# A change to a kernel

A Trainium2 kernel in raw Bass. Each change is traced through the code before it is run; then its result is given, and at the end why.

## The inputs

From the reference program:

~~~python
D_MODEL = 1024
BATCH = 1
SEQ = 256
DEPTH = 1
GRID_W = 64
CTX_LEN = 256
N_MOD = 6
EPS = 1e-6
F_GROUPS = 8
F_GROUP_DIM = 128
F_WIDTH = F_GROUPS * F_GROUP_DIM
D_INNER = 2 * D_MODEL
HEAD_DIM = 64
N_HEADS = D_INNER // HEAD_DIM
N_GROUPS = 4
HEADS_PER_GROUP = N_HEADS // N_GROUPS
D_STATE = 128
BC_WIDTH = N_GROUPS * D_STATE
CONV_K = 5
CHUNK = 128
N_EXPERTS = 32
TOP_K = 4
D_FF = D_MODEL
SWIGLU_LIMIT = 7.0
SWIGLU_ALPHA = 1.702
MOE_BLOCK = 128
OFF_X = 0
OFF_BF = OFF_X + D_INNER
OFF_BB = OFF_BF + BC_WIDTH
OFF_DT = OFF_BB + BC_WIDTH
OFF_CF = OFF_DT + 2 * N_HEADS
OFF_CB = OFF_CF + BC_WIDTH
OFF_Z = OFF_CB + BC_WIDTH
OFF_F = OFF_Z + D_INNER
OFF_GF = OFF_F + F_WIDTH
OFF_GS = OFF_GF + D_MODEL
IN_COLS = OFF_GS + D_MODEL
XB_CH = OFF_DT
CONV_CH = XB_CH + 2 * BC_WIDTH
DEPTH_2 = 2
GROUP = D_MODEL // N_GROUPS
CHUNK_2 = 64
HGRN_HEADS = 4
GLA_HEADS = 4
GLA_KEY = GROUP // (2 * GLA_HEADS)
GLA_GATE_RANK = 16
GLA_GATE_NORM = 16.0
RWKV_HEADS = 4
RWKV_DECAY_RANK = 64
def setup_inputs(seed=0):
    out = dict(first_inputs(seed))
    for name, value in second_inputs(seed + 1).items():
        if name != "x":
            out[name + "_2"] = value
    return out
def setup_inputs(seed=0):
    import zlib
    import numpy as np
    out = dict(_drawn_inputs(seed))
    spreads = {}
    factors = {'ctx': 2.69,
     'c_ctx': 2.869,
     'conv_b': 4.05,
     'ssd_norm_w': 2.67,
     'b_router': 3.187,
     'b_gate_up': 8.0,
     'b_down': 6.454,
     'ln1_g_2': 2.701,
     'ln2_g_2': 3.417,
     'ln2_b_2': 3.505,
     'hgrn_lb_logits_2': 5.695,
     'hgrn_norm_g_2': 22.452,
     'gla_gate_b_2': 7.056,
     'gla_norm_g_2': 23.291,
     'rwkv_w2_2': 7.322,
     'rwkv_a0_2': 6.337,
     'rwkv_k_k_2': 26.453,
     'rwkv_k_a_2': 7.441,
     'rwkv_r_k_2': 5.085,
     'rwkv_lnx_g_2': 22.822,
     'rwkv_lnx_b_2': 31.46,
     'rwkv_v0_2': 8.0,
     'rwkv_v1_2': 3.509,
     'rwkv_v2_2': 3.426}
    for name, (base, spread) in spreads.items():
        noise = np.random.default_rng([zlib.crc32(name.encode()), seed]).standard_normal(out[name].shape)
        drawn = base * np.exp(spread * noise) if base else spread * noise
        out[name] = jnp.asarray(drawn.astype(out[name].dtype))
    for name, factor in factors.items():
        out[name] = (out[name] * factor).astype(out[name].dtype)
    return out
~~~

## The kernel

This version passes the check below. Parts that the changes do not touch are left out, as marked.

~~~python
import concourse.bass as bass
from concourse import mybir
from contextlib import ExitStack
import numpy as np
F32 = mybir.dt.float32
ALU = mybir.AluOpType
ACT = mybir.ActivationFunctionType
D = 1024
KT = D // 128
N = 256
NHEAD = 32
D_IN = 2048
XB = 3072
OFF_DT, OFF_CF, OFF_Z, OFF_F, OFF_GF, OFF_GS = 3072, 3136, 4160, 6208, 7232, 8256
# ... lines 15 to 27 left out
FILL, _at = {}, 0
for _n, _k in FILLS:
# ... lines 30 to 35 stand in the diff
        ("rwkv_k_k_2", 4), ("rwkv_k_a_2", 4), ("rwkv_r_k_2", 4), ("rwkv_lnx_g_2", 4), ("rwkv_lnx_b_2", 4),
        ("rwkv_v0_2", 2), ("mu0", 8), ("mu1", 8), ("mus", 2), ("hgrn_norm_g_2", 2), ("gla_norm_g_2", 2)]
COL, _at = {}, 0
for _n, _k in VECS:
    COL[_n] = _at
    _at += _k
NTAB = (_at + 127) // 128
# ... lines 43 to 79 left out
def vector_rows(a):
    def rows(ap):
# ... lines 82 to 85 left out
    def add(at, ap, lo=0):
# ... lines 87 to 98 left out
        elif name in ("hgrn_norm_g_2", "gla_norm_g_2"):
# ... lines 100 to 104 left out
class Visit:
# ... lines 106 to 109 left out
    def unit(self, j):
        n = self.base * 9 + 2 + 9 * self.s + j
        return n % 6, (n // 6 + 1) * 32 if self.i is None else self.i * 96 + (n // 6 + 1) * 32
# ... lines 113 to 125 left out
def build(nc, a, out, where1, where2):
    ctx = ExitStack()
    with ctx:
# ... lines 129 to 131 left out
        def S(name):
            if name not in sems:
                sems[name] = ctx.enter_context(nc.semaphore(name))
            return sems[name]
        P = [ctx.enter_context(nc.psum_tensor(f"P{i}", [128, 512], F32)) for i in range(8)]
# ... lines 137 to 144 left out
        def k1(n):
            at, w = where1[n]
            return C1[:, at:at + w]
        def reg(at, *dims):
            v = R[:, at:at + int(np.prod(dims))]
            if len(dims) == 2:
                v = v.rearrange("p (a b) -> p a b", a=dims[0])
            if len(dims) == 3:
                v = v.rearrange("p (a b c) -> p a b c", a=dims[0], b=dims[1])
            return v
        hT = reg(0, KT, 2 * N)
        XT = reg(4096, 4, D_IN)
        BT = reg(12288, 4, 1024)
# ... lines 158 to 164 stand in the diff
        csil = reg(SCR + 2064, 2, 512)
        xload = reg(12288, 4, D)
        vload = reg(20480, NTAB, 128)
        modR = reg(24576, 2, 512)
        A1 = reg(SCR, 1024)
        EX = reg(SCR + 1024, 1024)
# ... lines 171 to 181 left out
        dtb = sb("dtb", [128, 64])
        n1s = sb("n1s", [128, 2 * KT])
# ... lines 184 to 197 stand in the diff
        sqb = reg(0, KT, N)
        WX = reg(2048, 6, 2048)
# ... lines 200 to 333 left out
        def proj(ap, c0, w):
            return [(w4(ap, 0, 512, c0, c0 + w), 4, w), (w4(ap, 512, 1024, c0, c0 + w), 4, w)]
        def down(ap, kt, n):
            out = [(w4(ap, 128 * kt, 128 * (kt + min(2, n)), 0, D), min(2, n), D)]
            if n > 2:
                out.append((w4(ap, 128 * (kt + 2), 128 * (kt + n), 0, D), n - 2, D))
            return out
        w_in = a["w_in"][0]
        xb_units = [proj(w_in, c0, 512) for c0 in (*range(0, XB, 512), OFF_CF, OFF_CF + 512)]
# ... lines 343 to 353 stand in the diff
            t0, t1 = CHUNKS2[c]
            return TILES2[t0][0], TILES2[t1 - 1][0] + TILES2[t1 - 1][1] - TILES2[t0][0]
# ... lines 356 to 363 stand in the diff
                     (f"gate{l}", 1), (f"vt{l}", 2), (f"gnA{l}", 1), (f"gnB{l}", 1), (f"sd{l}", 3),
                     (f"rot{l}", 2), (f"rv{l}", 1), (f"rs{l}", 4), (f"ro{l}", 1), (f"rnA{l}", 1), (f"rnB{l}", 1),
                     (f"out{l}", 4), (f"laA{l}", 1), (f"laB{l}", 1)]
            if l:
                jobs += [("rt1", 2), ("ht1", 4), ("rkn1", 1), ("xm", 8)]
            jobs += [(f"lbA{l}", 1), (f"lbB{l}", 1)]
        jobs += [("fin", 8)]
        START, at = {}, 0
        for name, k in jobs:
            START[name] = at
            at += k
# ... lines 375 to 380 stand in the diff
        def a_units(e):
            g, d = one_expert(a["w_gate_up"], e), one_expert(a["w_down"], e)
            return [proj(g, 512 * i, 512) for i in range(4)] + [down(d, 4 * i, 4) for i in range(2)]
# ... lines 384 to 388 left out
        def dense_halves(e):
# ... lines 390 to 392 left out
            for c0 in range(0, off, 256):
                w = min(256, off - c0)
# ... lines 395 to 401 stand in the diff
        def scalar(name, l):
            first = [x for x in ACTS if x not in ("lb_sig", "vm_sig")]
            return len(first) + ACTS.index(name) + 1 if l else first.index(name) + 1
        def mixed(name, l):
            return len(STEPS) * l + STEPS.index(name) + 1
# ... lines 407 to 451 left out
        def wait(eng, name, value):
            if not isinstance(value, int) or value > 0:
                eng.wait_ge(S(name), value)
        @block.sync
        def _(sp):
            cu = Count()
            def load(unit):
                slot = cu.n % 3
                if cu.n >= 3:
                    sp.wait_ge(S("unit_used"), cu.value(cu.n - 2))
# ... lines 462 to 470 left out
            def m_sweep(p):
                v0 = Visit(8 * p, None, 0)
                wait(sp, "m_pe", 88 * p)
                if p == 0:
                    sp.wait_ge(S("unit_used"), max(n for n in range(cu.n) if n % 3 == 0) + 1)
                m_load(v0, -2, 0, 0)
                if p == 0:
                    sp.wait_ge(S("unit_used"), max(n for n in range(cu.n) if n % 3 == 1) + 1)
                m_load(v0, -1, 1, 0)
                for x in visits8(sp, p):
                    e, first = x.expert(), x.i is None and x.s == 0
                    if first and p == 0:
                        sp.wait_ge(S("unit_used"), max(n for n in range(cu.n) if n % 3 == 2) + 1)
# ... lines 484 to 486 left out
                    if first and p == 0:
                        sp.wait_ge(S("mm_free"), START["out1"] + 4)
# ... lines 489 to 519 left out
            def a_sweep(p):
                v0 = Visit(NEXP * p, None, 0)
                wait(sp, "a_pool", v0.at(18, 0))
                if p == 0:
                    sp.wait_ge(S("unit_used"), cu.n - 2)
# ... lines 525 to 527 left out
                if p == 0:
                    sp.wait_ge(S("unit_used"), cu.n - 1)
                a_load(0, 1)
                if p == 0:
                    sp.wait_ge(S("unit_used"), cu.n)
# ... lines 533 to 578 left out
            sp.wait_ge(S("mm_free"), at)
# ... lines 580 to 582 left out
        def _(pe):
            cu, tick, ffc = Count(), Count(), Count()
            ident = k1("ident")
            def mm(out, lhsT, rhs, start=True, stop=True):
                return nc.tensor.matmul(out, lhsT, rhs, start=start, stop=stop, skip_group_check=True)
            def turn(out, in_):
                return nc.tensor.transpose(out, in_, ident[0:in_.shape[0], 0:in_.shape[0]])
            def unit():
                n = cu.n
                cu.n += 1
                extra = 0 if cu.i is None else cu.i * (cu.per // 3 * 32)
                pe.wait_ge(S(f"w_loaded{n % 3}"), extra + 32 * (n // 3 + 1))
                return n
            def wproj(n, w, k, c0, c1):
                return WS[:, 2 * (n % 3) + k // 4, (k % 4) * w + c0:(k % 4) * w + c1]
            def wdown(n, k, m):
                return WS[:, 2 * (n % 3) + k // 2, (k % 2) * D + 128 * m:(k % 2) * D + 128 * m + 128]
            def job(stage, i):
                n = START[stage] + i
                assert n == tick.n, (stage, i, n, tick.n)
# ... lines 603 to 609 stand in the diff
                return psum(stage, n)
# ... lines 611 to 615 left out
            def done(last):
                last.then_inc(S("mm_done"), 1)
            def unit_used():
                pe.wait_ge(S("mm_done"), tick.n)
                pe.sem_inc(S("unit_used"), 1)
            def empty_all():
                pe.wait_ge(S("mm_free"), tick.n)
# ... lines 623 to 628 left out
            def eight(stage, rhs):
                for u in range(2):
                    n = unit()
                    for j in range(4):
                        b = job(stage, 4 * u + j)
                        done(columns(b[:, 0:N], n, 512, 128 * j, 128 * j + 128, rhs))
                    unit_used()
# ... lines 636 to 640 left out
            def slices(stage, src, each):
# ... lines 642 to 644 left out
                pe.wait_ge(S("mm_free"), n - 3)
# ... lines 646 to 649 left out
            def squared(stage, src, n):
                slices(stage, src, lambda k: pe.wait_ge(S("squares"), KT * n + k + 1))
            pe.wait_ge(S("consts"), 16)
            pe.wait_ge(S("xin"), 32)
# ... lines 654 to 661 left out
            def mod_unit(u):
# ... lines 663 to 668 left out
                last.then_inc(S("unit_used"), 1)
# ... lines 670 to 694 left out
            def turn_tile(j):
                pe.wait_ge(S("conv_out"), j + 1)
                if j >= 2:
                    pe.wait_ge(S("turn_free"), j - 1)
# ... lines 699 to 701 left out
            for j in range(32):
# ... lines 703 to 714 left out
                done(last)
# ... lines 716 to 718 left out
                    turn_mod(3 + j // 4)
# ... lines 720 to 725 stand in the diff
            for c in range(4):
                for k in range(KT):
                    last = mm(b[:, 64 * c:64 * c + 64], hT[:, k, 128 * c:128 * c + 128], wproj(n, 64, k, 0, 64),
# ... lines 729 to 734 stand in the diff
                for q, (f, r) in enumerate((("TU", "TL"), ("SL", "SU"), ("ones", "ones"))):
# ... lines 736 to 741 stand in the diff
                d, step, c, g = SSD[i]
                tk = slice(128 * (c - 2), 128 * (c - 2) + 128)
                pe.wait_ge(S("A1_ready"), nx + 1)
                if nx:
                    pe.wait_ge(S("CB_ready"), nx)
                    pe.wait_ge(S("EX_ready"), nx)
                mm(P[4][:, 0:128], Bf[:, 4 * d + g, tk], Cf[:, 4 * d + g, tk])
                for h in range(8):
                    last = mm(P[5 + h // 4][:, 128 * (h % 4):128 * (h % 4) + 128], A1[:, 128 * h:128 * h + 128],
                              k1("TL" if d else "TU"))
                last.then_inc(S("seg_done"), 1)
# ... lines 753 to 773 stand in the diff
                        pe.wait_ge(S("dg_used"), nx)
                    for h in range(8):
# ... lines 776 to 803 stand in the diff
                        last = mm(acc(m), wdown(n, k, m), YT[:, 4 * u + k, :],
                                  u == 0 and k == 0 and m % 2 == 0, u == 3 and k == 3)
# ... lines 806 to 828 stand in the diff
            def router(i, ne, src):
                pe.wait_ge(S("router"), ROUTW[i])
                for c in range(2):
                    b = job(f"rt{i}", c)
# ... lines 833 to 1048 left out
                        pe.sem_inc(S("unit_used"), 1)
# ... lines 1050 to 1081 left out
                        pe.sem_inc(S("unit_used"), 1)
# ... lines 1083 to 1087 left out
                        pe.sem_inc(S("unit_used"), 1)
            def flat(x):
                return x.rearrange("p a b -> p (a b)")
            for l in range(2):
# ... lines 1092 to 1134 left out
                for i in range(8):
                    b = job(f"lm{l}", i)
                    h, q = i // 2, i % 2
                    hp, t, tk = slice(64 * (h % 2), 64 * (h % 2) + 64), h // 2, slice(128 * q, 128 * q + 128)
# ... lines 1139 to 1164 left out
                for c in range(4):
                    q, o = c // 2, slice(64 * (c % 2), 64 * (c % 2) + 64)
                    tk, n = slice(64 * c, 64 * c + 64), 4 * l + c
                    pe.wait_ge(S("S_ready"), 5 * l + c + 1)
                    fresh = True
                    for r in range(2):
                        for h in range(4):
                            hp, t, hv = slice(64 * (h % 2), 64 * (h % 2) + 64), h // 2, slice(64 * h, 64 * h + 64)
# ... lines 1173 to 1184 left out
                    for h in range(4):
                        hv = slice(64 * h, 64 * h + 64)
# ... lines 1187 to 1191 left out
                    for r in range(2):
                        for h in range(4):
                            hp, t, hv = slice(64 * (h % 2), 64 * (h % 2) + 64), h // 2, slice(64 * h, 64 * h + 64)
# ... lines 1195 to 1259 left out
                for h in range(8):
                    hp, hv = slice(64 * (h % 2), 64 * (h % 2) + 64), slice(64 * h, 64 * h + 64)
# ... lines 1262 to 1272 left out
                wo = [unit(), unit()]
# ... lines 1274 to 1294 left out
                for h in range(4):
                    hp, hv = slice(64 * (h % 2), 64 * (h % 2) + 64), slice(64 * h, 64 * h + 64)
# ... lines 1297 to 1346 left out
            def mark(ins, name):
                c = counts.setdefault(name, Count())
                c.n += 1
                ins.then_inc(S(name), 1)
                eng.wait_ge(S(name), c.value(c.n))
# ... lines 1352 to 1356 left out
        def _(dve):
# ... lines 1358 to 1362 left out
            def F(n, ins):
                ins.then_inc(S("mm_free"), 1)
                dve.wait_ge(S("mm_free"), n + 1)
            def ready(stage, i=0):
                n = START[stage] + i
                dve.wait_ge(S("mm_done"), n + 1)
                return n, psum(stage, n)
            def tt(out, a_, b_, op=ALU.mult):
                return v.tensor_tensor(out=out, in0=a_, in1=b_, op=op)
# ... lines 1372 to 1395 left out
            def mod_row(u):
                dve.wait_ge(S("unit_used"), u + 1 if u < 4 else 2 * u - 2)
# ... lines 1398 to 1420 left out
            for j in range(32 + 2):
                if j % 4 == 0 and j > 0:
                    mod_row(3 + j // 4)
                if j < 32:
                    sl = slice(0, 2) if j < 24 else slice(1, 2)
                    dve.wait_ge(S("mm_free"), START["xb"] + j + 1)
# ... lines 1427 to 1450 left out
                    mark(v.tensor_copy(dst, P[4 + i % 2][:, :].rearrange("p (c n) -> p c n", c=4)), "turn_free")
            mod_table(4, 12)
            dve.wait_ge(S("rows"), 48)
# ... lines 1454 to 1462 left out
            dve.wait_ge(S("mm_free"), START["seg"] + 4)
# ... lines 1464 to 1470 stand in the diff
                    dve.wait_ge(S("seg_done"), nx + 1)
                    mark(tt(CBm, P[4][:, 0:128], k1("TL" if d else "TU")), "CB_ready")
                    dve.wait_ge(S("EX_ready"), nx + 1)
                    if nx:
                        dve.wait_ge(S("dg_done"), nx)
                    mark(tt(MT.rearrange("p (h l) -> p h l", h=8), EX.rearrange("p (h l) -> p h l", h=8), over(8, CBm)),
                         "MT_ready")
                    dve.wait_ge(S("yo_done"), nx + 1)
                    mark(tt(YO.rearrange("p (h e) -> p h e", h=8), P[0][:, :].rearrange("p (h e) -> p h e", h=8),
                            ea[:, c, hs].unsqueeze(2).to_broadcast([128, 8, 64])), "yo_used")
                    V(tt(yg, yg, YO, ALU.add))
# ... lines 1482 to 1505 stand in the diff
            for i in range(8):
# ... lines 1507 to 1531 stand in the diff
                    mark(ins, "mix_step")
            for m in range(8):
                n, b = ready("wo", m)
# ... lines 1535 to 1613 left out
            def a_sweep(p):
                def step(ins, name, value):
# ... lines 1616 to 1629 left out
                if p == 0:
                    for name in ("a_u64f", "a_u32f", "a_t64c", "a_y64f", "a_y32f"):
                        dve.sem_inc(S(name), 1)
                    dve.wait_ge(S("mm_free"), START["xs"] + 16)
# ... lines 1634 to 1754 left out
            for l in range(2):
# ... lines 1756 to 1849 left out
                for lev in range(LEVELS + 1):
                    m = 2 * (LEVELS * l + lev)
                    for s_ in range(2):
                        four = slice(4 * s_, 4 * s_ + 4)
# ... lines 1854 to 2015 left out
        def _(act_):
            mark, note = marker(act_)
            roots = [0]
            def fn(out, in_, f, **kw):
                return nc.scalar.activation(out, in_, f, **kw)
            def A(ins):
                mark(ins, "act")
            def F(n, ins):
                ins.then_inc(S("mm_free"), 1)
                act_.wait_ge(S("mm_free"), n + 1)
            def ready(stage, i=0):
                n = START[stage] + i
                act_.wait_ge(S("mm_done"), n + 1)
                return n, psum(stage, n)
# ... lines 2030 to 2052 left out
            act_.dma_start(xload[:, 0:2, :], a["ctx"][0].rearrange("(c p) d -> p c d", p=128)).then_inc(S("xin"), 16)
            act_.dma_start(xload[:, 2:4, :], a["x"][0].rearrange("(c p) d -> p c d", p=128)).then_inc(S("xin"), 16)
# ... lines 2055 to 2060 left out
            for dst, src in ((dtb[:, :], a["dt_bias"]), (av, a["a_log"])):
                act_.dma_start(dst, src.rearrange("a b c -> a (b c)").to_broadcast([128, 64])).then_inc(S("rows"), 16)
            act_.dma_start(dskip, a["d_skip"].to_broadcast([128, 32])).then_inc(S("rows"), 16)
# ... lines 2064 to 2070 left out
            for j in range(33):
# ... lines 2072 to 2079 left out
                if j >= 1:
                    i = j - 1
                    act_.wait_ge(S("conv_done"), i + 1)
                    if i >= 2:
                        act_.wait_ge(S("turned"), min(i - 1, 24))
# ... lines 2085 to 2124 stand in the diff
            inverse_root(iv)
            shift(h2, h2, 0, lambda k: modT[:, 24 + k, 0:1], "h2_ready")
# ... lines 2127 to 2143 left out
            def a_sweep(p):
                def gate(x, n):
                    act_.wait_ge(S("a_gl64"), x.at(1, n + 1))
                    fn(sg64, gl64, ACT.Sigmoid, scale=1.702).then_inc(S("a_sg64"), 1)
                def gate_low(x, n):
                    act_.wait_ge(S("a_g32"), x.at(1, n + 1))
                    wait(act_, "a_act32", x.at(1, n))
                    fn(gl32[0:64, :], P[1][64:128, :], ACT.Copy).then_inc(S("a_shg"), 1)
                def gate_sig(x, n):
                    act_.wait_ge(S("a_gl32"), x.at(1, n + 1))
                    fn(sg32[0:64, :], gl32[0:64, :], ACT.Sigmoid, scale=1.702).then_inc(S("a_sg32"), 1)
                v0 = Visit(NEXP * p, None, 0)
                if p == 0:
                    act_.sem_inc(S("a_t32c"), 1)
# ... lines 2158 to 2162 left out
                for x in visits(act_, p):
                    act_.wait_ge(S("a_u32"), x.at(1, 1))
                    fn(ul32[0:64, :], P[3][64:128, :], ACT.Copy).then_inc(S("a_shu"), 1)
                    act_.wait_ge(S("a_t32"), x.at(1, 1))
                    fn(aT32, P[5][:, 0:256], ACT.Copy).then_inc(S("a_t32c"), 1)
# ... lines 2168 to 2173 left out
                    fn(ys32[0:64, :], P[7][64:128, :], ACT.Copy).then_inc(S("a_shy"), 1)
            def m_sweep(p):
# ... lines 2176 to 2185 left out
                for x in visits8(act_, p):
# ... lines 2187 to 2205 left out
                    wait(act_, "m_yfree", x.at(1, 0))
# ... lines 2207 to 2221 left out
            def project(l, upto):
                while held[0] < 32 * l + upto:
# ... lines 2224 to 2226 left out
                    fn(PT[0:w, ORDER2[j], :], P[j % 2][0:w, 0:N], ACT.Copy).then_inc(S("p_free"), 1)
# ... lines 2228 to 2231 left out
            for l in range(2):
# ... lines 2233 to 2245 left out
                act_.wait_ge(S("mm_free"), START[f"kkn{l}"] + 1)
# ... lines 2247 to 2261 left out
                        project(l, tiles("tk"))
# ... lines 2263 to 2293 left out
                def decays(i):
                    n, d = SPANS[i], df[i % 2]
                    act_.wait_ge(S("gl_diff"), 8 * l + i)
                    left, right = halves(d, n)
                    A(fn(right, halves(cum, n)[1] if n == 64 else right, ACT.Exp))
                    mark(fn(left, left, ACT.Exp, scale=-1.0), "gl_exp")
# ... lines 2300 to 2335 left out
        def _(pool):
# ... lines 2337 to 2340 left out
            def tt(out, a_, b_, op=ALU.mult):
                return g_.tensor_tensor(out=out, in0=a_, in1=b_, op=op)
            def over(k, x):
                return x.unsqueeze(1).to_broadcast([128, k, x.shape[1]])
# ... lines 2345 to 2354 stand in the diff
                hs = slice(32 * d + 8 * g, 32 * d + 8 * g + 8)
                if nx:
                    pool.wait_ge(S("seg_done"), nx)
                mark(tt(A1.rearrange("p (h l) -> p h l", h=8), dA[:, c, hs].unsqueeze(2).to_broadcast([128, 8, 128]),
                        over(8, k1("SU" if d else "SL"))), "A1_ready")
# ... lines 2360 to 2375 stand in the diff
                    nx += 1
            pool.wait_ge(S("squares"), KT)
# ... lines 2378 to 2382 left out
            pool.wait_ge(S("mm_free"), START["ht0"] + 4)
# ... lines 2384 to 2392 left out
            def a_sweep(p):
                def offset(e):
                    return pool.value_load(offs[0:1, bass.ds(e + 32 * p, 1)], min_val=0, max_val=NEXP * 32)
                def turn(value):
                    wait(pool, "a_pool", value)
                    pool.sem_inc(S("a_pool"), 1)
# ... lines 2399 to 2408 left out
                if p == 0:
                    pool.sem_inc(S("a_yfree"), 1)
                    pool.wait_ge(S("cnt_ready"), 1)
                    pool.wait_ge(S("mm_free"), START["xs"] + 8)
                wait(pool, "a_u32", v0.at(1, 0))
                columns(v0, 0, v0.at(18, 0))
                pool.wait_ge(S("a_brow"), v0.at(16, 16))
                wait(pool, "a_gl32", v0.at(1, 0))
                spread(v0, 0, 1)
                columns(v0, 1, v0.at(18, 10))
                wait(pool, "a_act32", v0.at(1, 0))
                spread(v0, 1, 6)
                if p == 0:
                    pool.wait_ge(S("mm_free"), START["xs"] + 16)
                for x in visits(pool, p):
# ... lines 2424 to 2443 left out
                    pool.sem_inc(S("a_yfree"), 1)
            def m_sweep(p):
# ... lines 2446 to 2451 left out
                if p == 0:
                    pool.wait_ge(S("cnt_ready"), 2)
                    pool.wait_ge(S("mm_free"), START["xm"] + 8)
                v0 = Visit(8 * p, None, 0)
                wait(pool, "m_pe", 88 * p)
                columns(v0, 0)
                columns(v0, 1)
                for x in visits8(pool, p):
# ... lines 2460 to 2472 left out
                    pool.sem_inc(S("m_yfree"), 1)
# ... lines 2474 to 2564 left out
~~~

## The check

Each version is built for the chip and then run in the instruction-level simulator with its race detector on. The run must end, and the outputs must be finite and agree with the reference within bounds. A version can fail by a data race, a semaphore race, a deadlock, NaN or inf, wrong values, a read of memory that it has not written, or a refusal by the build. The simulator fills memory that was never written with NaN and refuses most reads of bytes that still belong to an earlier tile.

## Change 1, to the kernel above

~~~diff
--- before.py
+++ after.py
@@ -30,6 +30,19 @@
     FILL[_n] = (_at, _at + _k)
     _at += _k
 assert _at == 8 * len(ORDER2)
+FRONT = ([("gs", m) for m in range(8)] + [("u", i) for i in range(4)] + [("z", 0), ("z", 1)]
+         + [("f1", f) for f in range(4)] + [("z", 2), ("z", 3)] + [("f1", f) for f in range(4, 8)]
+         + [("z", 4), ("z", 5)] + [("f2", i) for i in range(4)] + [("z", 6), ("z", 7)] + [("gf", m) for m in range(8)])
+FRONT_MM = [(j, k) for j, (kind, _) in enumerate(FRONT) for k in range({"f1": 2, "f2": 4}.get(kind, 8))]
+PARTS1 = ([("dt", 24), ("seg1", 8), ("seg3", 12)]
+          + [((g, q), k) for g, ks in enumerate(([10, 10, 5, 5, 5, 5, 6, 6], [3] * 8, [3] * 8, [3] * 6 + [7, 7]))
+             for q, k in enumerate(ks)]
+          + [("end1", 16), ("end2", 8), ("end3", 56)])
+PART1, _at = {}, 0
+for _n, _k in PARTS1:
+    PART1[_n] = (_at, _at + _k)
+    _at += _k
+assert _at == len(FRONT_MM)
 VECS = [("b_mod", 48), ("norm1_w", 8), ("norm2_w", 8), ("conv_w", 160), ("conv_b", 32),
         ("ssd_norm_w", 16), ("final_norm_w", 8), ("ln1_g_2", 16), ("ln1_b_2", 16), ("ln2_g_2", 16),
         ("ln2_b_2", 16), ("hgrn_lb_logits_2", 4), ("gla_gate_b_2", 2), ("rwkv_w0_2", 4), ("rwkv_a0_2", 4),
@@ -158,7 +171,7 @@
         Bf = reg(16384, 8, N)
         Cf = reg(18432, 8, N)
         Y = reg(20480, 2, D_IN)
-        H = reg(24576, 2, 4, 512)
+        H = reg(24576, 2, 2, 512)
         SCR = 28672
         craw = reg(SCR, 2, 2, 260)
         cacc = reg(SCR + 1040, 2, 512)
@@ -184,14 +197,16 @@
         cs = sb("cs", [128, 2 * KT])
         st = sb("st", [128, 16])
         inv = ea.rearrange("p c h -> p (c h)")[:, 0:512]
-        zs = reg(SCR, 2, 512)
         junk = reg(SCR + 1024, 2048)
-        YT = reg(4096, 16, N)
-        GT = reg(8192, KT, N)
-        MX = reg(10240, KT, N)
-        U = reg(12288, 2, D)
-        V_ = reg(14336, 8, 512)
-        UT = reg(18432, 8, N)
+        zt = reg(SCR, 2, N)
+        zs = [BT[:, :, 512 * i:512 * i + 128] for i in range(2)]
+        YT = reg(12288, 16, N)
+        GS = hT[:, :, 0:N]
+        GF = [Bf[:, t, :] for t in (0, 1, 2, 4, 5, 6)] + [Cf[:, t, :] for t in range(2)]
+        MX = reg(24576, KT, N)
+        U = reg(26624, 2, D)
+        V_ = [XT[:, f % 4, 512 * (f // 4):512 * (f // 4) + 512] for f in range(8)]
+        UT = [XT[:, i, 1024:1536] for i in range(4)]
         SPB = 2048 + 32 * N + 2048 + a["const2"].shape[1]
         B0 = SPB
         h2 = reg(0, KT, N)
@@ -343,11 +358,11 @@
         units1 = ([proj(a["w_mod"][0], 512 * i, 512) for i in range(4)]
                   + [u for i in range(8) for u in (xb_units[i], proj(a["w_mod"][0], 512 * (4 + i), 512))]
                   + [proj(w_in, OFF_DT, 64)]
-                  + [proj(w_in, OFF_Z + 512 * i, 512) for i in range(4)]
-                  + [down(a["w_ssd_out"][0], 4 * i, 4) for i in range(4)]
                   + [proj(w_in, OFF_GS + 512 * i, 512) for i in range(2)]
                   + [proj(w_in, OFF_F + 512 * i, 512) for i in range(2)]
+                  + [proj(w_in, OFF_Z + 512 * i, 512) for i in range(4)]
                   + [proj(w_in, OFF_GF + 512 * i, 512) for i in range(2)]
+                  + [down(a["w_ssd_out"][0], 4 * i, 4) for i in range(4)]
                   + [proj(a["w_four_out"][0], 512 * i, 512) for i in range(2)]
                   + [proj(a["w_o"][0], 512 * i, 512) for i in range(2)])
         def chunk2(l, c):
@@ -356,8 +371,8 @@
         def units2(l):
             return ([proj(a["w_in_2"][l], *chunk2(l, c)) for c in range(8)]
                     + [proj(a["w_out_2"][l], 512 * i, 512) for i in range(2)])
-        jobs = [("xin", 8), ("ss1", 1), ("tab", (NTAB + 3) // 4), ("xb", 32), ("dt", 1), ("seg", 4), ("z", 8),
-                ("ytr", 8), ("gs", 8), ("u", 4), ("ff1", 8), ("ff2", 4), ("gf", 8), ("four", 8), ("wo", 8),
+        jobs = [("xin", 8), ("ss1", 1), ("tab", (NTAB + 3) // 4), ("xb", 32), ("dt", 1), ("seg", 4),
+                ("ytr", 8), ("four", 8), ("wo", 8),
                 ("ss2", 1), ("rt0", 2), ("ht0", 4), ("wT0", 1), ("rkn0", 1), ("xs", 16), ("ss3", 1)]
         for l in range(2):
             jobs += [(f"lr{l}", 3), (f"kkn{l}", 1), (f"vmA{l}", l), (f"vmB{l}", l), (f"tk{l}", 3), (f"lm{l}", 8), (f"rkv{l}", 1),
@@ -375,6 +390,8 @@
         PAIRED = {f"{x}{l}" for l in range(2)
                   for x in ("lr", "kkn", "vmA", "vmB", "tk", "lm", "rkv", "gate", "vt", "gnA", "gnB", "sd", "rot")}
         def psum(stage, n):
+            if stage in ("dt", "seg"):
+                return P[n % 2]
             return P[2 + n % 2] if stage in PAIRED else P[n % 4]
         def one_expert(ap, e):
             return ap[0][bass.ds(e, 1)].rearrange("a b c -> (a b) c")
@@ -395,7 +412,8 @@
                 us.append([(a[k][0][:, cols][:, c0:c0 + w].rearrange("(k p) c -> p k c", p=128), KT, w)
                            for k in ("ffn_w_gate_2", "ffn_w_up_2")])
             return us + [down(a["ffn_w_down_2"][0][cols, :], k, n) for k, n in ((0, 4), (4, 4), (8, 3))]
-        SSD = [(d, step, ((0, 1, 2, 3), (1, 0, 3, 2))[d][step], g) for d in range(2) for step in range(4) for g in range(4)]
+        SSD = [(d, step, ((0, 1, 2, 3), (1, 0, 3, 2))[d][step], g) for g in range(4) for step in range(4) for d in range(2)]
+        STATES = [(d, step, g) for d, step, c, g in SSD if step < 3]
         STEPS = ["ang_ready", "rw_shift", "wa_ready", "kk_sq", "v_shift", "cum", "cum_prev", "vm", "abk_ready", "rkr_ready",
                  "inv_end", "o_ready", "o_sq", "qk_ready", "hsq", "gla_ready", "rc_sq", "mix_ready"]
         ACTS = ["lb_sig", "tanh_ready", "wa_sig", "cum_exp", "prev_exp", "vm_sig", "sin_ready", "hsig", "f_log", "hg_sig"]
@@ -603,7 +621,7 @@
                 tick.n += 1
                 if i == 0 and n:
                     pe.wait_ge(S("mm_free"), n)
-                elif stage in PAIRED:
+                elif stage in PAIRED or stage == "seg":
                     pe.wait_ge(S("mm_free"), n - 1)
                 elif n >= 4:
                     pe.wait_ge(S("mm_free"), n - 3)
@@ -720,6 +738,42 @@
                 if j % 4 == 3:
                     unit_used()
                     mod_unit(4 + j // 4)
+            fu = [0]
+            def front(name):
+                for q in range(*PART1[name]):
+                    j, k = FRONT_MM[q]
+                    kind, i = FRONT[j]
+                    if k == 0:
+                        if kind in ("gs", "gf") and i % 4 == 0 or kind in ("u", "z") and i % 2 == 0:
+                            fu[0] = unit()
+                        if j >= 2:
+                            pe.wait_ge(S("f_free"), j - 1)
+                    if k == 1 and j and (FRONT[j - 1][0] in ("gs", "gf") and FRONT[j - 1][1] % 4 == 3
+                                         or FRONT[j - 1][0] in ("u", "z") and FRONT[j - 1][1] % 2 == 1):
+                        pe.wait_ge(S("f_done"), j)
+                        pe.sem_inc(S("unit_used"), 1)
+                    b = P[2 + j % 2]
+                    if kind in ("gs", "gf"):
+                        last = mm(b[:, 0:N], wproj(fu[0], 512, k, 128 * (i % 4), 128 * (i % 4) + 128), hT[:, k, N:2 * N],
+                                  k == 0, k == 7)
+                        end = k == 7
+                    elif kind in ("u", "z"):
+                        c = N + 128 * (i % 2)
+                        last = mm(b[:, :], hT[:, k, c:c + 128], wproj(fu[0], 512, k, 0, 512), k == 0, k == 7)
+                        end = k == 7
+                    elif kind == "f1":
+                        last = mm(b[:, :], U[:, k, 128 * i:128 * i + 128], k1("dft")[:, 512 * k:512 * k + 512], k == 0, k == 1)
+                        end = k == 1
+                    else:
+                        h, t = k // 2, k % 2
+                        last = mm(b[:, 256 * h:256 * h + 256], k1(("dfc", "dfs")[t]), V_[2 * i + h][:, 256 * t:256 * t + 256],
+                                  t == 0, t == 1)
+                        end = k == 3
+                    if end:
+                        last.then_inc(S("f_done"), 1)
+                    if q == len(FRONT_MM) - 1:
+                        pe.wait_ge(S("f_done"), len(FRONT))
+                        pe.sem_inc(S("unit_used"), 1)
             n = unit()
             turn_mod(11)
             b = job("dt", 0)
@@ -729,6 +783,7 @@
                               k == 0, k == KT - 1)
             done(last)
             unit_used()
+            front("dt")
             pe.wait_ge(S("dA_ready"), 1)
             for c in range(4):
                 b = job("seg", c)
@@ -736,6 +791,8 @@
                     mm(b[:, 64 * q:64 * q + 32], k1(f), dA[:, c, 0:32])
                     last = mm(b[:, 64 * q + 32:64 * q + 64], k1(r), dA[:, c, 32:64])
                 done(last)
+                if c % 2:
+                    front(f"seg{c}")
             empty_all()
             nx = ns = 0
             def decays(i, nx):
@@ -753,21 +810,20 @@
             for i, (d, step, c, g) in enumerate(SSD):
                 if step >= 2:
                     tk = slice(128 * (c - 2), 128 * (c - 2) + 128)
-                    if SSD[i - 1][1] < 2:
-                        decays(i, nx)
-                    pe.wait_ge(S("H_ready"), 12 * d + 4 * (step - 1) + g + 1)
+                    pe.wait_ge(S("H_ready"), STATES.index((d, step - 1, g)) + 1)
                     if nx:
                         pe.wait_ge(S("yo_used"), nx)
-                    mm(P[0][:, :], Cf[:, 4 * d + g, tk], H[:, d, g, :]).then_inc(S("yo_done"), 1)
+                    mm(P[0][:, :], Cf[:, 4 * d + g, tk], H[:, g % 2, d, :]).then_inc(S("yo_done"), 1)
                 if step < 3:
                     pe.wait_ge(S("XW_ready"), ns + 1)
                     if ns:
                         pe.wait_ge(S("H_ready"), ns)
                     mm(P[1][:, :], BT[:, c, 512 * d + 128 * g:512 * d + 128 * g + 128], XW).then_inc(S("st_done"), 1)
                     ns += 1
+                if i + 1 < len(SSD) and SSD[i + 1][1] >= 2:
+                    decays(i + 1, nx + 1 if step >= 2 else nx)
+                front((g, i % 8))
                 if step >= 2:
-                    if i + 1 < len(SSD) and SSD[i + 1][1] >= 2:
-                        decays(i + 1, nx + 1)
                     pe.wait_ge(S("XD_ready"), nx + 1)
                     pe.wait_ge(S("MT_ready"), nx + 1)
                     if nx:
@@ -776,28 +832,21 @@
                         last = mm(P[7][:, 64 * h:64 * h + 64], MT[:, 128 * h:128 * h + 128], XD[:, 64 * h:64 * h + 64])
                     last.then_inc(S("dg_done"), 1)
                     nx += 1
-            def tokens_wide(stage, units):
-                for u in range(units):
-                    n = unit()
-                    for c in range(2):
-                        b = job(stage, 2 * u + c)
-                        for k in range(KT):
-                            last = mm(b[:, :], hT[:, k, N + 128 * c:N + 128 * c + 128], wproj(n, 512, k, 0, 512),
-                                      k == 0, k == KT - 1)
+            for name in ("end1", "end2", "end3"):
+                front(name)
+            pe.wait_ge(S("dg_used"), nx)
+            pe.wait_ge(S("f_free"), len(FRONT))
+            pe.wait_ge(S("mix_step"), 1)
+            for u in range(4):
+                if u < 2:
+                    for i in range(4 * u, 4 * u + 4):
+                        b = job("ytr", i)
+                        for tt in range(2):
+                            for c in range(2):
+                                last = turn(b[:, 256 * tt + 128 * c:256 * tt + 128 * c + 128],
+                                            Y[:, c, 256 * i + 128 * tt:256 * i + 128 * tt + 128])
                         done(last)
-                    unit_used()
-            pe.wait_ge(S("dg_used"), nx)
-            tokens_wide("z", 4)
-            pe.wait_ge(S("mix_step"), 1)
-            for i in range(8):
-                b = job("ytr", i)
-                for tt in range(2):
-                    for c in range(2):
-                        last = turn(b[:, 256 * tt + 128 * c:256 * tt + 128 * c + 128],
-                                    Y[:, c, 256 * i + 128 * tt:256 * i + 128 * tt + 128])
-                done(last)
-            empty_all()
-            for u in range(4):
+                pe.wait_ge(S("mm_free"), START["ytr"] + 2 * (u + 1))
                 n = unit()
                 for k in range(4):
                     for m in range(8):
@@ -806,23 +855,7 @@
                 last.then_inc(S("unit_used"), 1)
             pe.wait_ge(S("unit_used"), cu.n)
             pe.sem_inc(S("acc_done"), 1)
-            eight("gs", lambda k: hT[:, k, N:2 * N])
-            tokens_wide("u", 2)
-            empty_all()
-            for f in range(8):
-                b = job("ff1", f)
-                for c in range(2):
-                    last = mm(b[:, :], U[:, c, 128 * f:128 * f + 128], k1("dft")[:, 512 * c:512 * c + 512], c == 0, c == 1)
-                done(last)
-            empty_all()
-            for i in range(4):
-                b = job("ff2", i)
-                for q in range(2):
-                    mm(b[:, 256 * q:256 * q + 256], k1("dfc"), V_[:, 2 * i + q, 0:256], True, False)
-                    last = mm(b[:, 256 * q:256 * q + 256], k1("dfs"), V_[:, 2 * i + q, 256:512], False, True)
-                done(last)
-            eight("gf", lambda k: hT[:, k, N:2 * N])
-            eight("four", lambda k: UT[:, k, :])
+            eight("four", lambda k: UT[k // 2][:, N * (k % 2):N * (k % 2) + N])
             pe.wait_ge(S("mix_step"), 3)
             eight("wo", lambda k: MX[:, k, :])
             squared("ss2", sc1, 0)
@@ -1464,7 +1497,15 @@
             mark(tt(wst, dtt, ea[:, :, 64:128]), "wst_ready")
             nx = ns = 0
             dve.wait_ge(S("Y_init"), 2)
-            for d, step, c, g in SSD:
+            def gate_y(i):
+                g, c, j = i // 2, i % 2, FRONT.index(("z", i))
+                b, four = P[2 + j % 2][:, :].rearrange("p (q n) -> p q n", q=4), zs[i % 2]
+                dve.wait_ge(S("z_sig"), i + 1)
+                tt(four, four, b).then_inc(S("f_free"), 1)
+                dve.wait_ge(S("f_free"), j + 1)
+                yc = Y[:, c, 512 * g:512 * g + 512].rearrange("p (q n) -> p q n", q=4)
+                mark(tt(yc, yc, four), "z_used")
+            for i, (d, step, c, g) in enumerate(SSD):
                 hs = slice(32 * d + 8 * g, 32 * d + 8 * g + 8)
                 yg = Y[:, c - 2, 512 * g:512 * g + 512] if step >= 2 else None
                 if step >= 2:
@@ -1482,24 +1523,21 @@
                 if step < 3:
                     dve.wait_ge(S("st_done"), ns + 1)
                     if step == 0:
-                        mark(v.tensor_copy(H[:, d, g, :], P[1][:, :]), "H_ready")
+                        mark(v.tensor_copy(H[:, g % 2, d, :], P[1][:, :]), "H_ready")
                     else:
-                        hv = H[:, d, g, :].rearrange("p (h e) -> p h e", h=8)
+                        hv = H[:, g % 2, d, :].rearrange("p (h e) -> p h e", h=8)
                         V(tt(hv, hv, ea[:, c, 128 + 32 * d + 8 * g:128 + 32 * d + 8 * g + 8].unsqueeze(2)
                              .to_broadcast([128, 8, 64])))
-                        mark(tt(H[:, d, g, :], H[:, d, g, :], P[1][:, :], ALU.add), "H_ready")
+                        mark(tt(H[:, g % 2, d, :], H[:, g % 2, d, :], P[1][:, :], ALU.add), "H_ready")
                     ns += 1
                 if step >= 2:
                     dve.wait_ge(S("dg_done"), nx + 1)
                     mark(tt(yg, yg, P[7][:, :], ALU.add), "dg_used")
                     nx += 1
-            for i in range(8):
-                n, b = ready("z", i)
-                u, c = i // 2, i % 2
-                dve.wait_ge(S("z_sig"), i + 1)
-                F(n, tt(zs[:, i % 2, :], zs[:, i % 2, :], b[:, :]))
-                yc = Y[:, c, 512 * u:512 * u + 512]
-                mark(tt(yc, yc, zs[:, i % 2, :]), "z_used")
+                if g and i % 8 in (3, 5):
+                    gate_y(2 * (g - 1) + (i % 8 == 5))
+            gate_y(6)
+            gate_y(7)
             rooted()
             V(ts(Y[:, 0, :], Y[:, 0, :], st[:, 0:1], None, ALU.mult, ALU.bypass))
             mark(ts(Y[:, 1, :], Y[:, 1, :], st[:, 1:2], None, ALU.mult, ALU.bypass), "mix_step")
@@ -1507,25 +1545,17 @@
                 n, b = ready("ytr", i)
                 V(ts(YT[:, 2 * i, :], b[:, 0:N], col("ssd_norm_w", 2 * i), None, ALU.mult, ALU.bypass))
                 F(n, ts(YT[:, 2 * i + 1, :], b[:, N:2 * N], col("ssd_norm_w", 2 * i + 1), None, ALU.mult, ALU.bypass))
-            dve.wait_ge(S("mm_free"), START["gs"] + 8)
             dve.wait_ge(S("acc_done"), 1)
             for i in range(4):
-                ins = tt(MX[:, 2 * i:2 * i + 2, :], P[4 + i][:, :].rearrange("p (t n) -> p t n", t=2), GT[:, 2 * i:2 * i + 2, :])
+                ins = tt(MX[:, 2 * i:2 * i + 2, :], P[4 + i][:, :].rearrange("p (t n) -> p t n", t=2), GS[:, 2 * i:2 * i + 2, :])
                 if i < 3:
                     V(ins)
                 else:
                     mark(ins, "mix_step")
-            for f in range(8):
-                n, b = ready("ff1", f)
-                F(n, v.tensor_copy(V_[:, f, :], b[:, :]))
-            for i in range(4):
-                n, b = ready("ff2", i)
-                F(n, v.tensor_copy(UT[:, 2 * i:2 * i + 2, :], b[:, :].rearrange("p (t n) -> p t n", t=2)))
-            dve.wait_ge(S("mm_free"), START["gf"] + 8)
             for m in range(8):
                 n, b = ready("four", m)
-                F(n, tt(zs[:, m % 2, 0:N], b[:, 0:N], GT[:, m, :]))
-                ins = tt(MX[:, m, :], MX[:, m, :], zs[:, m % 2, 0:N], ALU.add)
+                F(n, tt(zt[:, m % 2, :], b[:, 0:N], GF[m]))
+                ins = tt(MX[:, m, :], MX[:, m, :], zt[:, m % 2, :], ALU.add)
                 if m < 7:
                     V(ins)
                 else:
@@ -2085,40 +2115,60 @@
                         act_.wait_ge(S("conv_out"), i - 1)
                     s = slice(0, 2 * N) if i < 24 else slice(N, 2 * N)
                     mark(fn(csil[:, i % 2, s], cacc[:, i % 2, s], ACT.Sigmoid), "conv_sig")
+            fj = [0]
+            def front(name):
+                q = PART1[name][1]
+                while fj[0] < len(FRONT) and (q == len(FRONT_MM) or FRONT_MM[q][0] > fj[0]):
+                    j = fj[0]
+                    kind, i = FRONT[j]
+                    b = P[2 + j % 2]
+                    fj[0] += 1
+                    act_.wait_ge(S("f_done"), j + 1)
+                    if kind == "z":
+                        if i >= 2:
+                            act_.wait_ge(S("z_used"), i - 1)
+                        mark(fn(zs[i % 2], b[:, :].rearrange("p (q n) -> p q n", q=4), ACT.Sigmoid), "z_sig")
+                        continue
+                    wait(act_, "f_free", j)
+                    if kind == "gs":
+                        ins = fn(GS[:, i, :], b[:, 0:N], ACT.Sigmoid)
+                    elif kind == "gf":
+                        ins = fn(GF[i], b[:, 0:N], ACT.Sigmoid)
+                    elif kind == "u":
+                        ins = fn(U[:, i % 2, 512 * (i // 2):512 * (i // 2) + 512], b[:, :], ACT.Copy)
+                    else:
+                        ins = fn((V_ if kind == "f1" else UT)[i], b[:, :], ACT.Copy)
+                    ins.then_inc(S("f_free"), 1)
+                    act_.wait_ge(S("f_free"), j + 1)
             act_.wait_ge(S("abs"), 1)
             mark(fn(dA, dA, ACT.Exp, scale=-1.0), "exp_neg")
             A(fn(av, av, ACT.Exp))
             act_.wait_ge(S("one_more"), 1)
             mark(fn(dA, dA, ACT.Ln), "ln")
+            front("dt")
             for c in range(4):
                 n, b = ready("seg", c)
                 F(n, fn(ea[:, c, :], b[:, 0:192], ACT.Exp))
-            for nx in range(16):
-                act_.wait_ge(S("seg_done"), nx + 1)
-                if nx:
-                    act_.wait_ge(S("MT_ready"), nx)
-                A(fn(EX[:, 0:512], P[5][:, :], ACT.Exp))
-                mark(fn(EX[:, 512:1024], P[6][:, :], ACT.Exp), "EX_ready")
-            for i in range(8):
-                n, b = ready("z", i)
-                if i >= 2:
-                    act_.wait_ge(S("z_used"), i - 1)
-                mark(fn(zs[:, i % 2, :], b[:, :], ACT.Sigmoid), "z_sig")
+                if c % 2:
+                    front(f"seg{c}")
+            nx = 0
+            for i, (d, step, c, g) in enumerate(SSD):
+                if i + 1 < len(SSD) and SSD[i + 1][1] >= 2:
+                    act_.wait_ge(S("seg_done"), nx + 1)
+                    if nx:
+                        act_.wait_ge(S("MT_ready"), nx)
+                    A(fn(EX[:, 0:512], P[5][:, :], ACT.Exp))
+                    mark(fn(EX[:, 512:1024], P[6][:, :], ACT.Exp), "EX_ready")
+                    nx += 1
+                front((g, i % 8))
+            front("end1")
+            front("end2")
             act_.wait_ge(S("z_used"), 8)
             for c in range(2):
                 A(fn(junk, Y[:, c, :], ACT.Square, accum_out=st[:, c:c + 1]))
             A(fn(st[:, 0:2], st[:, 0:2], ACT.Ln, scale=1.0 / D_IN, bias=eps(0)))
             inverse_root(st[:, 0:2])
-            for m in range(8):
-                n, b = ready("gs", m)
-                F(n, fn(GT[:, m, :], b[:, 0:N], ACT.Sigmoid))
-            for i in range(4):
-                n, b = ready("u", i)
-                F(n, fn(U[:, i % 2, 512 * (i // 2):512 * (i // 2) + 512], b[:, :], ACT.Copy))
-            act_.wait_ge(S("mix_step"), 2)
-            for m in range(8):
-                n, b = ready("gf", m)
-                F(n, fn(GT[:, m, :], b[:, 0:N], ACT.Sigmoid))
+            front("end3")
             iv = inv[:, 0:N]
             square(sc1, xT, 0, "mm_free", lambda k: START["wo"] + k + 1)
             log_of("ss2", 0, iv, N, 1.0 / D, 0)
@@ -2345,10 +2395,12 @@
             def heads(x):
                 return x.unsqueeze(2).to_broadcast([128, 8, 64])
             mark(g_.memset(craw, 0.0), "pool_set")
-            pool.wait_ge(S("wst_ready"), 1)
+            pool.wait_ge(S("rows"), 48)
+            pool.wait_ge(S("turn_free"), 16)
             for c in range(2):
                 mark(tt(Y[:, c, :].rearrange("p (h e) -> p h e", h=32), XT[:, 2 + c, :].rearrange("p (h e) -> p h e", h=32),
                         dskip.unsqueeze(2).to_broadcast([128, 32, 64])), "Y_init")
+            pool.wait_ge(S("wst_ready"), 1)
             nx = ns = 0
             def steps(i, nx):
                 d, step, c, g = SSD[i]
@@ -2360,16 +2412,14 @@
             for i, (d, step, c, g) in enumerate(SSD):
                 hs = slice(32 * d + 8 * g, 32 * d + 8 * g + 8)
                 xg = XT[:, c, 512 * g:512 * g + 512].rearrange("p (h e) -> p h e", h=8)
-                if step >= 2 and SSD[i - 1][1] < 2:
-                    steps(i, nx)
                 if step < 3:
                     if ns:
                         pool.wait_ge(S("st_done"), ns)
                     mark(tt(XW.rearrange("p (h e) -> p h e", h=8), xg, heads(wst[:, c, hs])), "XW_ready")
                     ns += 1
+                if i + 1 < len(SSD) and SSD[i + 1][1] >= 2:
+                    steps(i + 1, nx + 1 if step >= 2 else nx)
                 if step >= 2:
-                    if i + 1 < len(SSD) and SSD[i + 1][1] >= 2:
-                        steps(i + 1, nx + 1)
                     if nx:
                         pool.wait_ge(S("dg_done"), nx)
                     mark(tt(XD.rearrange("p (h e) -> p h e", h=8), xg, heads(dtt[:, c, hs])), "XD_ready")
~~~

### Trace

1. The hunks, in order.
- FRONT, FRONT_MM and PART1 split 256 matmuls into parts.
- H shrinks to `reg(24576, 2, 2, 512)`.
- `zs` moves into BT, YT to 12288, GS into hT columns 0:256, GF into Bf/Cf, MX to 24576, U to 26624, V_ and UT into XT, and `zt` is at SCR.
- units1 is reordered, six stages leave `jobs`, and dt/seg use P[0] and P[1].
- SSD is ordered by g, then step, then d; STATES indexes H_ready.
- PE gets `front`, with f_done, f_free and banks P[2], P[3]. `decays` moves, and ytr is interleaved with the down projection.
- DVE gets `gate_y`; ACT gets its own `front`; Pool waits on rows/turn_free before Y_init and reorders `steps`.

2. Counts. FRONT_MM is gs 64 + u 32 + z 64 + f1 16 + f2 16 + gf 64 = 256. PARTS1 is 24+8+12, then 52+24+24+32, then 16+8+56 = 256, so the assertion holds. Group 0 ends at 96, exactly jobs j0 to j11 (gs, u). Group 1 is z0, z1, f1 0..3 (j12..17); group 2 is j18..23; group 3 is z4, z5, f2 (j24..29). z6, z7 are end1 and gf is j32..39.

3. Units. FRONT takes gs 2, u 2, z 4, gf 2, and units1 now lists GS, F, Z, GF after OFF_DT, then the down units. Releases at `k == 1` follow gs3, gs7, u1, u3, z1, z3, z5, z7, gf3; the last matmul gives the tenth. Each waits `f_done` first. f1 and f2 jobs do have a k of 1, so the releases after z1 and z5 occur. With three slots, taking unit n+1 before releasing n cannot block.

4. Job numbers. VECS totals 402, so NTAB is 4; dt is n=42 and seg 43..46. dt is in P[0], seg0 in P[1], seg1 in P[0], seg2 in P[1]. seg1 waits `mm_free` 43 (dt freed), seg2 waits 44 (seg0 freed). Forty jobs leave, a multiple of four, so later `n % 4` and `n % 2` banks are unchanged. dt's i == 0 wait on mm_free 42 has emptied P[2] and P[3] of xb before front. empty_all clears P[0], P[1] before yo and st.

5. Can f_free be met by the wrong increment, since ACT and DVE both raise it? For j=12 and 13, ACT has waited for 12 after j11; gate_y(0) raises 13 after z_sig 1, and gate_y(1) raises 14 after waiting 13. ACT's j14 does `wait(act_, "f_free", j)`, 14. The chain is total. PE at j waits j-1, so the previous user of `P[2 + j % 2]` is finished.

6. Deadlock in group 1. Indices 0..7 hold steps 0,0,1,1,2,2,3,3. z0 ends in part 2; ACT signals z_sig 1 there; DVE runs gate_y(0) at index 3. In part 5 PE ends z1 and starts f1_0, needing f_free 13, already possible. ACT at index 5 wants f_free 14, from gate_y(1), after dg_done of index 5. That needs PE's diagonal matmul of index 5, which needs XD, MT and dg_used; DVE's MT needs EX issued by ACT at index 4. No cycle. Part 6 needs f_free 14 for j15, after index 5's diagonal was issued. Group 2 repeats this.

7. Group 3 has parts of 7. Part 6 covers j26 k2..3, all of j27, and j28 k0. j27 needs 26 (gate_y(5), index 5); j28 needs 27, from ACT's front at index 6. Before that front ACT needs seg_done for index 7, which PE issues by `decays(i + 1, ...)` before `front`, and MT_ready of index 6, which needs the earlier diagonal and EX. Part 7's j29 needs 28, again from index 6. End: j30 needs 29, j32 needs 31 by gate_y(6), j33 needs 32 by gate_y(7). j35 needs j33 freed in ACT's end3, after z_used 8 and the root, neither waiting on PE's gf of end3. It closes.

8. SSD pipeline. Pool's steps(i+1) writes A1 after seg_done of index i, PE's decays waits A1_ready plus the former CB_ready and EX_ready. XW waits st_done ns. STATES has the same order as ns. For step 2, yo waits for step 1's state, and DVE waits yo_done before it updates H at step 2. In step 3 yo waits for `(d, 2, g)`. The chunks of Y and the recurrences per (d, g) keep their order. `H[:, g % 2, d, :]` is reused only after its yo reads.

9. Overwrites of live data.
- GS takes context columns of hT. Their last printed PE read is dt, before front; f_done orders ACT's write, and front reads only N:2N.
- U at 26624..28672 starts where H now ends; modR ends at 25600.
- `zs` takes BT columns 0:128 and 512:640, group 0 of both directions, whose last read precedes z0's matmuls on PE. PE matmuls complete in program order by the Trainium skill's TensorE page, so f_done covers them.
- V_[0..3] takes group 0 of XT, written in group 1. Pool's XW and XD reads are covered by XW_ready and XD_ready, which PE waited for before those f1 matmuls. V_[4..7] takes group 1 in group 2, UT group 2 in group 3.
- GF leaves Bf 3 and 7 out and is written after every SSD read anyway.
- YT covers BT after zs is used up: the DVE waits z_used itself.
- MX covers H after acc_done.

10. Y_init is earlier. It reads XT after turn_free 16; X is the first 2048 columns, 16 tiles, and DVE raises turn_free once per tile in tile order. dskip is covered by rows 48, the value of its three loads. Y at 20480 covers vload, whose table transposes precede xb on PE. The destination slices in the left-out conversion lines cannot be read, but the count fits. Scratch writes still wait for wst_ready.

11. PSUM values. f2 has h=0 finished before h=1's start clears the bank's bits, so no partial sum is lost. UT[i] columns 256h are k = 2i+h, matching `UT[k // 2]`. DVE's `tt(four, four, b)` has one PSUM input, and ACT's read of that bank is ended by z_sig. Shapes [128, 4, 128] agree.

12. ytr and accumulation. u needs YT up to 4u+3, thus 2u+2 jobs: `START["ytr"] + 2 * (u + 1)` is exact, with four and then eight jobs issued. Accumulators P[4..7] are free after dg_used, and transposes touch P[0..3] only, after f_free 40. DVE's removed gs and gf waits are replaced through acc_done, which PE raises after f_free 40. `junk` overwrites scratch only after z_used 8, itself after the last dg_done.

13. Are there left-out users of the moved regions? A const2 area begins about 12288 by SPB; its loading wait is left out. U occupied that area until ff1 before, YT until acc_done now, both ahead of four; no printed line shows a conflict.

14. No fault is found. The riskiest access is ACT's V_ write into XT group 0 while Pool still works on XT; it is closed by PE's `pe.wait_ge(S("XD_ready"), nx + 1)` before the next group's f1 and by f_done. The forecast is a pass, with the remaining doubt on left-out region users.

Verdict before the run: it passes the check (chance of passing: 82 in 100).

### Result

The version passed the check. It also gave the right result on a Trainium2 chip.

## Why change 1 passed

A near version deadlocked:

~~~text
DeadlockException: Deadlock detected!
simulate(): machine quiescent with 20 timeline(s) still parked — deadlock:
  Core 0: PE waits for ACT, ACT waits for DVE, DVE waits for PE.
  The program has branches, so an instruction said to be still to come may never run.
  Core 0: PE is stuck at I-3180 (Matmult, kernel.py:605): f_free (Sem137) is 13 and must be >= 14. ACT I-21479 (Activation, kernel.py:2050) would add 1, but ACT is stuck at it; 26 more instructions would add to it.
[cut]
~~~

From that version to this one:

~~~diff
--- before.py
+++ after.py
@@ -1535,6 +1535,6 @@
                     mark(tt(yg, yg, P[7][:, :], ALU.add), "dg_used")
                     nx += 1
-                if g and i % 8 in (3, 6):
-                    gate_y(2 * (g - 1) + (i % 8 == 6))
+                if g and i % 8 in (3, 5):
+                    gate_y(2 * (g - 1) + (i % 8 == 5))
             gate_y(6)
             gate_y(7)
~~~

The tightest place is the second gate in each of groups 1 to 3: `if g and i % 8 in (3, 5)`. In group 1, part 5 holds matmuls 15 to 17, the end of z1 (j13) and both matmuls of j14. Part 6 starts j15, so PE waits for `f_free` 14, and it does so in `front((g, i % 8))`, ahead of index 6's diagonal matmuls. Only `gate_y(1)` gives the 14th count. Placed at index 5, it needs `dg_done` of index 5, which PE issues before part 6.

The near version called it at index 6, after `dg_done` of index 6. There PE waits at `f_free` 13 for 14. ACT, which frees j14 in its index 5 front, is likely held by its own `wait(act_, "f_free", j)` for 14. DVE waits for index 6's diagonal, which stands behind PE's wait. That is the printed ring of PE, ACT and DVE. That the PE wait is j15's and that group 1 is the first group met are likely: the counts fit, but the message names no job.

The deciding rule comes from the code: the count must be raised behind a diagonal that PE issues before the front part that waits for it. The message confirms it.

The trace in hindsight. The forecast was right. Step 6 decided it: it placed `gate_y(1)` behind index 5's diagonal and found that "Part 6 needs f_free 14 for j15, after index 5's diagonal was issued". That is the margin the near version lost. Recounted and found right: 256 matmuls, dt as job 42, 40 removed jobs, and step 7's `f_free` 26 for j27. Step 14 named the `V_` write as riskiest; the near run shows the gate's index to be a close risk too. Step 10 relied on left-out conversion lines, and step 13 on a left-out loading wait; the pass settles both for the simulator's run, and the chip gave the right result.

To carry over. When filler matmuls are cut into parts between the steps of a pipeline, find for each part the counts its new jobs wait for, and check that the engine raising each depends only on work the waiting engine issues before that wait.
